# A change to a kernel

A Trainium2 kernel in raw Bass. Each change is traced through the code before it is run; then its result is given, and at the end why.

## The inputs

From the reference program:

~~~python
D_MODEL = 1024
BATCH = 1
SEQ = 128
DEPTH = 1
DEC_BATCH = 1
DEC_SEQ = 2048
PAST_LEN = 128
GRID_W = 64
D_MIX = D_MODEL
D_ATT = D_MIX // 2
D_CONV = D_MIX - D_ATT
HEAD_DIM = 64
V_DIM = 2 * HEAD_DIM
N_ATT_HEADS = D_ATT // V_DIM
CONV_W = 3
ROPE_FREQS = HEAD_DIM // 4
ROPE_BASE = 10000.0
Q_BLOCK = 128
EPS = 1e-6
SPLITS = (D_ATT, D_ATT, D_ATT, D_ATT, D_CONV, D_CONV, D_CONV, D_CONV)
D_IN = sum(SPLITS)
kernel_name = "hymba_diffattn_shortconv_dit_step"
_drawn_inputs = setup_inputs
def setup_inputs(seed: int = 0) -> dict:
    key = jax.random.key(seed)
    ks = jax.random.split(key, 20)
    f = jnp.float32
    nrm = lambda k, s, sc: jax.random.normal(k, s, f) * sc
    return {
        "x_prompt": nrm(ks[0], (BATCH, SEQ, D_MODEL), 1.0),
        "x_sample": nrm(ks[1], (DEC_BATCH, DEC_SEQ, D_MODEL), 1.0),
        "cache_k": nrm(ks[2], (DEC_BATCH, DEPTH, PAST_LEN, N_ATT_HEADS, 2, HEAD_DIM), 1.0),
        "cache_v": nrm(ks[3], (DEC_BATCH, DEPTH, PAST_LEN, N_ATT_HEADS, V_DIM), 1.0),
        "c": nrm(ks[4], (DEC_BATCH, D_MODEL), 1.0),
        "c_ctx": nrm(ks[5], (D_MODEL,), 1.0),
        "norm_w": 1.0 + nrm(ks[6], (DEPTH, D_MODEL), 0.02),
        "w_ada": nrm(ks[7], (DEPTH, D_MODEL, 3 * D_MODEL), 0.5 * D_MODEL ** -0.5),
        "b_ada": nrm(ks[8], (DEPTH, 3 * D_MODEL), 0.02),
        "w_in": nrm(ks[9], (DEPTH, D_MODEL, D_IN), D_MODEL ** -0.5),
        "q_norm_w": 1.0 + nrm(ks[10], (DEPTH, HEAD_DIM), 0.02),
        "k_norm_w": 1.0 + nrm(ks[11], (DEPTH, HEAD_DIM), 0.02),
        "lambda_q1": nrm(ks[12], (DEPTH, HEAD_DIM), 0.1),
        "lambda_k1": nrm(ks[13], (DEPTH, HEAD_DIM), 0.1),
        "lambda_q2": nrm(ks[14], (DEPTH, HEAD_DIM), 0.1),
        "lambda_k2": nrm(ks[15], (DEPTH, HEAD_DIM), 0.1),
        "subln_w": 1.0 + nrm(ks[16], (DEPTH, V_DIM), 0.02),
        "conv_w": nrm(ks[17], (DEPTH, CONV_W, D_CONV), CONV_W ** -0.5),
        "conv_b": nrm(ks[18], (DEPTH, D_CONV), 0.02),
        "w_out": nrm(ks[19], (DEPTH, D_MIX, D_MODEL), D_MIX ** -0.5),
    }
def setup_inputs(seed=0):
    import zlib
    import numpy as np
    out = dict(_drawn_inputs(seed))
    spreads = {}
    factors = {'cache_k': 8.0,
     'cache_v': 8.0,
     'norm_w': 2.843,
     'q_norm_w': 8.0,
     'k_norm_w': 2.739,
     'lambda_q1': 8.0,
     'lambda_k1': 4.597,
     'lambda_q2': 64.0,
     'lambda_k2': 8.0,
     'subln_w': 64.0,
     'conv_b': 26.682}
    for name, (base, spread) in spreads.items():
        noise = np.random.default_rng([zlib.crc32(name.encode()), seed]).standard_normal(out[name].shape)
        drawn = base * np.exp(spread * noise) if base else spread * noise
        out[name] = __import__('jax').numpy.asarray(drawn.astype(out[name].dtype))
    for name, factor in factors.items():
        out[name] = (out[name] * factor).astype(out[name].dtype)
    return out
~~~

## The kernel

This version passes the check below. Parts that the changes do not touch are left out, as marked.

~~~python
import math
from contextlib import ExitStack
import numpy as np
import concourse.bass as bass
from concourse import mybir
F32 = mybir.dt.float32
F32R = mybir.dt.float32r
ALU = mybir.AluOpType
ACT = mybir.ActivationFunctionType
AX = mybir.AxisListType
P = 128
D = 1024
DJ = D // P
SAMPLE, PROMPT, CACHE = 2048, 128, 128
T = SAMPLE + PROMPT
KEYS = SAMPLE + CACHE
KCOLS = KEYS + PROMPT
H = 4
HD = 64
N = 512
NG = -(-T // N)
GW = -(-T // (NG * 64)) * 64
GROUPS = [(g * GW, min(GW, T - g * GW)) for g in range(NG)]
TG = NG - 1
SPLIT = SAMPLE - GROUPS[TG][0]
XG = 256
XGROUPS = [(g * XG, XG) for g in range(SAMPLE // XG)] + [(SAMPLE, PROMPT)]
KT = KEYS // P
TILES = T // P
EPS = 1e-6
LAM_INIT = 0.8 - 0.6 * math.exp(-0.3 * 0)
BANKS = 5
# ... lines 33 to 35 left out
QT = SAMPLE // P
NORM_AT = {2: 0, 4: 1, 5: 2, 6: 3}
ITS = H * QT // 4
# ... lines 39 to 44 stand in the diff
        return
    eng.wait_ge(sem, value)
def hymba_layer(nc, a):
    spill = {}
    for name, shape in (("k", [H, 2, P, KCOLS]), ("q", [H, 2, P, T]), ("v", [H, P, KT + 1, 2, P]),
                        ("ga", [H, P, T]), ("cv", [H, 2, P, T]), ("att", [H, P, T])):
        spill[name] = nc.dram_tensor(f"spill_{name}", shape, F32, kind="Internal").ap()
    ctx = ExitStack()
    with ctx:
        def sb(name, shape, dt=F32, c=ctx):
            return c.enter_context(nc.sbuf_tensor(name, shape, dt))
        def sem(name):
            return ctx.enter_context(nc.semaphore(name))
        ps = ctx.enter_context(nc.psum_tensor("ps", [P, 8, N], F32))
        cst = sb("cst", [P, 3, P])
        ident, ones, blk = cst[:, 0], cst[:, 1], cst[:, 2]
        small = sb("small", [P, 67])
        norm_w, qk_w, subln = small[:, 0:8], small[:, 8:10], small[:, 10:11]
# ... lines 63 to 69 stand in the diff
        lamj = sb("lamj", [P, 2, HD])
        lamt = sb("lamt", [P, 6])
        lamc = sb("lamc", [P, 2])
        sublns = sb("sublns", [P, 1])
        qks = sb("qks", [P, 2])
        tick = sb("tick", [P, 1])
# ... lines 76 to 87 stand in the diff
            w = sb("w", [P, 5, 2, DJ, P], F32R, actx)
            raw = sb("raw", [P, 2, DJ, P], F32, actx)
            scr = sb("scr", [P, 8000], F32, actx)
        with ExitStack() as bctx:
# ... lines 92 to 98 left out
            atto = sb("atto", [P, 2, 2 * P], F32, bctx)
# ... lines 100 to 107 left out
        with ExitStack() as cctx:
# ... lines 109 to 115 left out
            crs = sb("crs", [P, 2, N], F32, cctx)
            cy = sb("cy", [P, 2, N], F32, cctx)
            sb("pad1", [P, 352], F32, cctx)
            mix = sb("mix", [P, 2, 2, DJ, N], F32R, cctx)
            xr = sb("xr", [P, 2, DJ, N], F32, cctx)
        xs = scr[:, 0:4096].rearrange("p (b j t) -> p b j t", b=2, j=DJ)
        xsq = scr[:, 4096:6144].rearrange("p (j t) -> p j t", j=DJ)
        xstd, xrstd = scr[:, 6144:6400], scr[:, 6400:6656]
        vraw = scr[:, 4352:4864]
        vhi, vlo = scr[:, 6656:7168], scr[:, 7168:7680]
        cosT, sinT = scr[:, 0:T], scr[:, T:2 * T]
        qsq, qhi, qlo = ([scr[:, 2 * T + (2 * i + b) * N:2 * T + (2 * i + b + 1) * N] for b in range(2)] for i in range(3))
        qrs, qzn, qt1, qt2 = ([qx[:, 2 * i + b] for b in range(2)] for i in range(4))
        sig = scr[:, 0:2 * N].rearrange("p (b n) -> p b n", b=2)
        gs, ccs, cc_, chi, clo = (scr[:, i * N:(i + 1) * N] for i in range(2, 7))
        ub = scr[:, 7 * N:7 * N + SAMPLE + 2]
        up = scr[:, 7 * N + SAMPLE + 2:7 * N + SAMPLE + 2 + PROMPT + 2]
        g0 = 7 * N + SAMPLE + PROMPT + 4
        gcb = scr[:, g0:g0 + T]
        def useq(tg):
            c0, n = GROUPS[tg]
# ... lines 137 to 143 stand in the diff
        s_raw2 = [sem(f"s_raw2{i}") for i in range(2)]
        s_craw = sem("s_craw")
        s_rope = sem("s_rope")
        stored = sem("stored")
# ... lines 148 to 151 left out
        sc_ready = sem("sc_ready")
        mod_mm = sem("mod_mm")
        mod_ch = sem("mod_ch")
        sq_ready = sem("sq_ready")
        sum_mm = sem("sum_mm")
        std_ready = sem("std_ready")
# ... lines 158 to 160 left out
        hhi_ready = sem("hhi_ready")
        hlo_ready = sem("hlo_ready")
        w_hi = sem("w_hi")
        w_lo = sem("w_lo")
        z_mm = sem("z_mm")
        z_used = sem("z_used")
        hi_ready = sem("hi_ready")
        lo_ready = sem("lo_ready")
# ... lines 169 to 206 left out
        pv_mm = sem("pv_mm")
        att_evac = sem("att_evac")
        att_stored = [sem(f"att_stored{i}") for i in range(2)]
# ... lines 210 to 231 left out
        XN = len(XGROUPS)
# ... lines 233 to 238 left out
        def r32(ap):
            return ap.bitcast(F32R)
        def v_tiles(g):
            return range(max(0, 2 * g - 3), 2 * g - 1) if g < XN else range(2 * g - 3, TILES)
        def trbank(g):
            cnt = TGROUPS[g][1]
            return ps[:, 5 + g % 2, 0:cnt * P] if g < 4 else ps[:, 4, 2 * P:(2 + cnt) * P]
        @block.sync
        def _(sp):
            def load_w(c, buf):
                sp.dma_start(raw[:, buf], a["w_in"][c]).then_inc(s_raw[buf], 16)
            sp.dma_start(cst[:], a["cst"]).then_inc(s_const, 16)
# ... lines 251 to 284 stand in the diff
            for g in range(1, XN + 1):
                if g + 1 < XN:
# ... lines 287 to 292 stand in the diff
                if g == XN:
                    sp.wait_ge(hlo_ready, XN)
                    sp.wait_ge(sum_mm, XN)
                    sp.dma_start(scr[:, 0:2 * T], a["rope"]).then_inc(s_rope, 16)
                for t in v_tiles(g):
                    sp.wait_ge(hi_ready, 2 + t + 1)
                    sp.wait_ge(z_used, t + 1)
                    for hl, src in ((0, vhi), (1, vlo)):
                        sp.dma_start(spill["v"][:, :, t if t < TILES - 1 else KT, hl, :].rearrange("h p e -> p h e"),
                                     src.rearrange("p (h e) -> p h e", h=H)).then_inc(stored, 16)
            sp.wait_ge(nv_ready, 1)
            sp.dma_start(a["new_v"], vraw).then_inc(aux_stored, 16)
            for h in range(H):
                for u in range(QK_UNITS):
                    c0, n = GROUPS[u % NG]
                    if u == 2:
                        sp.wait_ge(w_lo, 6 + 2 * h)
                        load_w(7 + 2 * h, 1)
                    if u == 7:
                        sp.wait_ge(w_lo, 7 + 2 * h)
                        load_w(8 + 2 * h, 0)
# ... lines 314 to 317 left out
                    dst = spill["k"] if u < NG else spill["q"]
                    for hl, src in ((0, qhi), (1, qlo)):
                        sp.dma_start(dst[h, hl, :, c0:c0 + n], src[u % 2][:, 0:n]).then_inc(q_stored[u % 2], 16)
# ... lines 321 to 427 left out
            def load_x(tg):
                c0, n = GROUPS[tg]
                par = tg % 2
                wait(sp, o_used, DJ * (tg - 1))
                sp.dma_start(xr[:, par, :, 0:n], a["xT"][:, :, c0:c0 + n]).then_inc(c_x[par], 16)
# ... lines 433 to 437 left out
            sp.wait_ge(pv_mm, NT - 2)
# ... lines 439 to 441 left out
            sp.wait_ge(pv_mm, NT)
            sp.wait_ge(aux_stored, 16 * (1 + H + H * NG + 1))
            for i in range(2):
                sp.wait_ge(att_stored[i], 16 * ITS)
# ... lines 446 to 455 left out
                    sp.dma_start(a["y"][o, :, c0:c0 + n], yo[:, o % 4, 0:n]).then_inc(o_st[o % 4], 16)
            for i in range(4):
# ... lines 458 to 465 stand in the diff
                b = u % 2
                if unit:
                    n = GROUPS[u % NG][1]
                    t1, t2 = qt1[b][:, 0:n], qt2[b][:, 0:n]
                    cols = slice(GROUPS[u % NG][0], GROUPS[u % NG][0] + n)
# ... lines 471 to 473 left out
                    wait(pool, q_hi, k - 1)
                    wait(pool, q_lo, k - 1)
                    pool.tensor_tensor(t1, qzn[b][:, 0:n], cosT[:, cols], ALU.mult).then_inc(p_t1, 1)
                    pool.wait_ge(sh_ready, k + 1)
                    pool.tensor_tensor(t2, t2, sinT[:, cols], ALU.mult).then_inc(p_t2, 1)
                    pool.wait_ge(p_t1, 1 + k + 1)
                    pool.wait_ge(p_t2, k + 1)
                    pool.tensor_tensor(t1, t1, t2, ALU.add).then_inc(zr_ready, 1)
                if lo:
                    n = GROUPS[(u - 1) % NG][1]
                    pool.wait_ge(q_hi, k)
                    if u > 2 or not isinstance(h, int) or h > 0:
# ... lines 486 to 498 left out
            def factors(n, t):
# ... lines 500 to 506 left out
                for c in (0, 2, 1):
                    k0, k1 = PIECES[c]
                    pool.tensor_tensor(e1[:, b, k0:k1], e1[:, b, k0:k1],
                                       stt[:, b, 7, 3 + c:4 + c].to_broadcast([P, k1 - k0]), ALU.mult)\
                        .then_inc(e1_done, 1)
                pool.tensor_tensor(e0[:, t, k0:k1], e0[:, t, k0:k1], stt[:, b, 7, 1:2].to_broadcast([P, k1 - k0]), ALU.mult)\
# ... lines 513 to 515 left out
                pool.tensor_tensor(e0[:, t, k0:k1], e0[:, t, k0:k1], e1[:, b, k0:k1], ALU.add).then_inc(a1_ready, 1)
            for t in range(4):
                factors(t, t)
            with pool.Fori(1, ITS) as it:
                for t in range(4):
# ... lines 521 to 535 stand in the diff
                mm.then_inc(z_mm, 1)
            pe.wait_ge(s_const, 48)
# ... lines 538 to 573 stand in the diff
                if u % NG == 0:
                    pe.wait_ge(w_lo, QKC + 2 * h + u // NG + 1)
                pe.wait_ge(z_used, QK0 + k - 4)
                passes(ps[:, (QK0 + u) % BANKS, 0:n], lambda l, j: w[:, 4 if u < NG else 0, l, j, :],
# ... lines 578 to 586 left out
            with pe.Fori(0, H) as f:
                for tg in range(NG):
                    c0, n = GROUPS[tg]
                    for s in range(CV):
                        if tg == 0:
                            pe.wait_ge(w_lo, CVC + CV * f + s + 1)
                        pe.wait_ge(z_used, CV0 + CV_UNITS * f + CV * tg + s - 4)
                        passes(ps[:, (CV0 + s) % BANKS, 0:n], lambda l, j: w[:, CV_SLOT[s], l, j, :],
                               lambda r, j: hT[:, r, j, c0:c0 + n])
            def prompt_scores():
                pe.wait_ge(s_p, 16 * (6 * H + 1))
                pe.wait_ge(exp_done, 4 * NT)
                for m in range(2 * H):
                    for ver in range(2):
                        mm = pe.matmul(ps[:, m // 4, (m % 4) * P:(m % 4 + 1) * P], qp[:, ver, m], kp[:, m],
                                       start=(ver == 0), stop=(ver == 1))
                mm.then_inc(pr_mm, 1)
            def prompt_transposes():
                pe.wait_ge(pr_v, 7)
                for h in range(H):
                    mm = pe.transpose(ps[:, 2, h * P:(h + 1) * P], ap_[:, h * P:(h + 1) * P], ident)
                mm.then_inc(pr_mm, 1)
            def prompt_product():
                pe.wait_ge(pr_v, 8)
                for h in range(H):
                    for i, (l, r) in enumerate(((0, 0), (0, 1), (1, 0))):
                        mm = pe.matmul(ps[:, 3, h * P:(h + 1) * P], vp[:, h, l], atp[:, r, h],
                                       start=(i == 0), stop=(i == 2))
                mm.then_inc(pr_mm, 1)
            def transposes(n, t, g):
                j0, cnt = TGROUPS[g]
# ... lines 618 to 621 left out
                for i in range(cnt):
                    mm = pe.transpose(trbank(g)[:, i * P:(i + 1) * P], e0[:, t, (j0 + i) * P:(j0 + i + 1) * P], ident)
                mm.then_inc(t_mm, 1)
            def product(b, half, part):
# ... lines 626 to 628 left out
                for i in range(cut[part], cut[part + 1]):
                    j, l, r = todo[i]
                    mm = pe.matmul(ps[:, 7, b * 2 * P:(b + 1) * 2 * P], vb[:, j, l], at[:, b, r, j, :],
# ... lines 632 to 634 left out
            def scores(it, t, out, m, k0, k1):
                for ver in range(2):
                    for c0 in range(k0, k1, N):
# ... lines 638 to 640 left out
                        mm = pe.matmul(out[:, c0 - k0:c1 - k0], qb[:, t, ver, m], keys, start=(ver == 0), stop=(ver == 1))
                return mm
            def step(it, t, sc=True, tr=True, tr_last=True, pv=True):
                n = 4 * it + t
                for p in range(4):
                    if sc:
# ... lines 647 to 651 left out
                        pair = ps[:, 2 * (p % 2):2 * (p % 2) + 2, :].rearrange("p c n -> p (c n)")
# ... lines 653 to 690 left out
            def csums(k, n):
                pe.wait_ge(c_sq, k + 1)
                wait(pe, c_std, k - 1)
                pe.matmul(ps[:, 6 + k % 2, 0:n], ones, csq[:, k % 2, 0:n], start=True, stop=True).then_inc(c_sum, 1)
            def out_half(tg, o, half):
                n = GROUPS[tg][1]
                k = DJ * tg + o
                if half == 0:
# ... lines 699 to 702 left out
                    wait(pe, o_used, k - 3)
# ... lines 704 to 706 left out
                for i, (l, r) in enumerate(((0, 0), (0, 1), (1, 0))):
                    for j in js:
                        mm = pe.matmul(ps[:, k % 4, 0:n], wo[:, o, l, j], mix[:, tg % 2, r, j, 0:n],
                                       start=(half == 0 and i == 0 and j == H),
                                       stop=(half == 1 and i == 2 and j == H - 1))
                if half:
                    mm.then_inc(o_mm, 1)
# ... lines 714 to 720 left out
                    out_half(tg, o, 1)
                    if o in NORM_AT and tg + 1 < NG:
                        csums(H * (tg + 1) + NORM_AT[o], GROUPS[tg + 1][1])
# ... lines 724 to 734 stand in the diff
            def v_hi(t):
                act.wait_ge(z_mm, t + 1)
                act.wait_ge(stored, 32 * (2 + t))
                act.activation(r32(vhi), ps[:, t % BANKS, :], ACT.Copy).then_inc(hi_ready, 1)
            def x_square(g):
# ... lines 740 to 758 stand in the diff
                wait(act, rstd_ready, g)
# ... lines 760 to 775 stand in the diff
                tiles = list(v_tiles(g))
                for t in tiles[:-1]:
                    v_hi(t)
                act.wait_ge(xn_ready, g + 1)
                if g == 0:
                    act.wait_ge(mod_ch, 3)
                for j in range(DJ):
                    hm = act.activation(xs[:, g % 2, j, 0:n], xs[:, g % 2, j, 0:n], ACT.Identity,
                                        scale=mult[:, j, v:v + 1], bias=mod[:, j, v:v + 1])
# ... lines 785 to 793 stand in the diff
            for t in v_tiles(XN):
                v_hi(t)
            act.wait_ge(stored, 32 * (2 + V_UNITS))
            act.wait_ge(aux_stored, 16)
            def qk_unit(h, u, sq=True, root=True, hi=True):
                k = QK_UNITS * h + u
                b = u % 2
                if sq:
                    n = GROUPS[u % NG][1]
                    act.wait_ge(z_mm, QK0 + k + 1)
                    act.wait_ge(sum_mm, XN + k - 1)
                    act.activation(qsq[b][:, 0:n], ps[:, (QK0 + u) % BANKS, 0:n], ACT.Square).then_inc(sq_ready, 1)
                if root:
                    n = GROUPS[(u - 1) % NG][1]
                    act.wait_ge(sum_mm, XN + k)
                    act.wait_ge(z_used, QK0 + k - 2)
                    act.activation(qrs[1 - b][:, 0:n], ps[:, 5 + (XN + u - 1) % 2, 0:n], ACT.Sqrt,
                                   scale=1.0 / HD, bias=eps[:]).then_inc(std_ready, 1)
# ... lines 812 to 853 left out
            def prompt_hi():
                act.wait_ge(pr_mm, 2)
                act.activation(atp[:, 0].rearrange("p h t -> p (h t)"), ps[:, 2, :], ACT.Copy).then_inc(pr_a, 1)
            def prompt_out():
                act.wait_ge(pr_mm, 3)
                act.activation(pro[:], ps[:, 3, :], ACT.Copy).then_inc(pr_a, 1)
                act.wait_ge(pr_a, 3)
                act.dma_start(spill["att"][:, :, SAMPLE:T].rearrange("h p t -> p h t"),
                              pro[:].rearrange("p (h t) -> p h t", h=H)).then_inc(aux_stored, 16)
            def wo_hi(n):
                act.wait_ge(c_raw[n % 2], 16 * (n // 2 + 1))
                act.activation(wo[:, n, 0], worw[:, n % 2], ACT.Copy).then_inc(c_whi, 1)
            def tr_hi(n, t, g):
                j0, cnt = TGROUPS[g]
                act.wait_ge(t_mm, 5 * n + g + 1)
                if g == 0 and t % 2 == 0:
                    wait(act, pv_mm, n - 2)
                act.activation(at[:, t // 2, 0, j0:j0 + cnt, (t % 2) * P:(t % 2 + 1) * P],
                               trbank(g).rearrange("p (j q) -> p j q", j=cnt), ACT.Copy).then_inc(t_hi, 1)
            def step(it, t, sc=True, tr=True, tr_last=True, out=True):
                n = 4 * it + t
# ... lines 875 to 894 stand in the diff
                        for mc in range(2):
                            dst = e0[:, t] if mc == 0 else e1[:, b]
                            em = act.activation(dst[:, SAMPLE:KEYS], ps[:, 4, mc * P:(mc + 1) * P], ACT.Exp,
# ... lines 898 to 900 left out
                    if sc:
                        act.wait_ge(mx_done, 4 * n + p + 1)
                        if p == 0:
                            wait(act, t_mm, 5 * (n - 3))
                        if p == 2:
                            wait(act, a_ready, 2 * (n - 1) - 1)
                        if p == 3:
                            wait(act, a1_ready, n - 1)
                        dst = e0[:, t] if m == 0 else e1[:, b]
                        act.activation(dst[:, c * 1024:(c + 1) * 1024],
                                       ps[:, 2 * c:2 * c + 2, :].rearrange("p c n -> p (c n)"), ACT.Exp,
                                       bias=stt[:, b, 0, 3 * m + c:3 * m + c + 1],
# ... lines 913 to 918 stand in the diff
                    act.wait_ge(d_done, n + 1)
                    act.activation(stt[:, b, 3, :], stt[:, b, 2, :], ACT.Exp).then_inc(f_done, 1)
            for it in range(3):
# ... lines 922 to 927 left out
            for n in range(NT, NT + S_OUT - 1):
                step(n // 4, n % 4, sc=False, tr=n < NT + S_TR, tr_last=n <= NT + S_TR,
# ... lines 930 to 945 left out
            def square(tg, h):
# ... lines 947 to 950 left out
                wait(act, c_sum, k - 1)
                act.activation(csq[:, k % 2, 0:n], atr[:, h, 0:n], ACT.Square).then_inc(c_sq, 1)
            def root(tg, h):
# ... lines 954 to 956 left out
                wait(act, c_y1, k - 1)
                act.activation(crs[:, k % 2, 0:n], ps[:, 6 + k % 2, 0:n], ACT.Sqrt, scale=1.0 / P, bias=eps[:])\
                    .then_inc(c_std, 1)
            def mix_hi(tg, h):
# ... lines 961 to 963 left out
                wait(act, o_mm, DJ * (tg - 1))
                act.activation(mix[:, tg % 2, 0, h, 0:n], cy[:, k % 2, 0:n], ACT.Copy).then_inc(c_hi, 1)
# ... lines 966 to 971 left out
                    if h >= 2:
                        mix_hi(tg, h - 2)
# ... lines 974 to 979 stand in the diff
            dve.tensor_scalar(sublns[:], subln, 1.0 - LAM_INIT, None, ALU.mult).then_inc(lam_ch, 1)
            dve.tensor_scalar(qks[:, 0:1], qk_w[:, 0:1], HD ** -0.5, None, ALU.mult).then_inc(lam_ch, 1)
            dve.tensor_copy(qks[:, 1:2], qk_w[:, 1:2]).then_inc(lam_ch, 1)
            dve.wait_ge(lam_e, 1)
            dve.tensor_tensor(lamt[:, 4:5], lamt[:, 3:4], lamt[:, 2:3], ALU.subtract).then_inc(lam_ch, 1)
            dve.wait_ge(lam_ch, 6)
# ... lines 986 to 994 stand in the diff
            def v_lo(t):
                dve.wait_ge(hi_ready, 2 + t + 1)
                dve.tensor_tensor(r32(vlo), ps[:, t % BANKS, :], vhi, ALU.subtract).then_inc(z_used, 1)
            def x_recip(g):
                n = XGROUPS[g][1]
# ... lines 1000 to 1028 stand in the diff
                dve.wait_ge(hhi_ready, g + 1)
                dve.tensor_tensor(hT[:, 1, :, c0:c0 + n], x, f32(hT[:, 0, :, c0:c0 + n]), ALU.subtract)\
# ... lines 1031 to 1040 stand in the diff
            dve.wait_ge(sum_mm, XN)
            dve.tensor_copy(vraw, ps[:, (TILES - 1) % BANKS, :]).then_inc(nv_ready, 1)
            v_lo(TILES - 1)
            dve.wait_ge(lam_ch, 7)
            def qk_unit(h, u):
# ... lines 1046 to 1050 left out
                dve.wait_ge(std_ready, XN + k + 1)
                dve.reciprocal(rs, rs).then_inc(rstd_ready, 1)
                dve.wait_ge(rstd_ready, XN + k + 1)
                wait(dve, p_t1, k)
                wait(dve, sh_ready, k - 1)
                dve.scalar_tensor_tensor(zn, ps[:, (QK0 + u) % BANKS, 0:n], qks[:, comp:comp + 1], rs,
                                         ALU.mult, ALU.mult).then_inc(z_used, 1)
                wait(dve, zr_ready, k)
# ... lines 1059 to 1171 left out
            def tr_lo(n, t, g):
                j0, cnt = TGROUPS[g]
                dve.wait_ge(t_hi, 5 * n + g + 1)
                cols = slice((t % 2) * P, (t % 2 + 1) * P)
# ... lines 1176 to 1304 left out
def _constants():
    blk = np.zeros((P, P), np.float32)
    blk[:HD, :HD] = blk[HD:, HD:] = 1.0
    return np.stack([np.eye(P, dtype=np.float32), np.ones((P, P), np.float32), blk], axis=1)
def kernel(**inputs):
# ... lines 1310 to 1312 left out
    def cols(v):
        return np.ascontiguousarray(v.reshape(-1, P).T)
    tokens = np.concatenate([x["x_sample"][0], x["x_prompt"][0]], axis=0)
    xT = tokens.T.reshape(DJ, P, T).transpose(1, 0, 2)
    w_in = x["w_in"][0].reshape(DJ, P, 32, P).transpose(2, 1, 0, 3)
    q0, k0, v0, ga0, cb0, cc0, ch0, gc0 = range(0, 32, 4)
# ... lines 1319 to 1323 left out
    small = np.concatenate([
        cols(x["norm_w"][0]), np.tile(x["q_norm_w"][0], 2)[:, None], np.tile(x["k_norm_w"][0], 2)[:, None],
# ... lines 1326 to 1356 left out
~~~

## The check

Each version is built for the chip and then run in the instruction-level simulator with its race detector on. The run must end, and the outputs must be finite and agree with the reference within bounds. A version can fail by a data race, a semaphore race, a deadlock, NaN or inf, wrong values, a read of memory that it has not written, or a refusal by the build. The simulator fills memory that was never written with NaN and refuses most reads of bytes that still belong to an earlier tile.

## Change 1, to the kernel above

~~~diff
--- before.py
+++ after.py
@@ -39,6 +39,8 @@
 TGROUPS = [(0, 4), (4, 4), (8, 4), (12, 4), (16, 1)]
 PIECES = [(0, 1024), (1024, SAMPLE), (SAMPLE, KEYS)]
 S_COMB, S_TR, S_PV, S_OUT = 2, 3, 5, 7
+GATES = [(0, 3), (3, 3), (6, 2)]
+G0 = T - 3 * P
 NT = H * QT
 def wait(eng, sem, value):
     if isinstance(value, int) and value <= 0:
@@ -63,7 +65,9 @@
         taps, b_ada = small[:, 11:27], small[:, 27:51]
         c_in = small[:, 51:67]
         eps = sb("eps", [P, 1])
-        sc = sb("sc", [P, DJ, 2])
+        sc = sb("sc", [P, DJ, 32])
+        sel = sb("sel", [P, 2])
+        modg = sb("modg", [P, 3 * P])
         mod = sb("mod", [P, 24, 2])
         mult = sb("mult", [P, DJ, 2])
         lamv = sb("lamv", [P, 4, HD])
@@ -76,12 +80,13 @@
         cw = sb("cw", [P, 4])
         with ExitStack() as actx:
             with ExitStack() as mctx:
-                sb("pad", [P, 2 * DJ * T - 24 * P - 2 * DJ * P], F32, mctx)
+                wad = sb("wad", [P, 4, 4, DJ, P], F32, mctx)
                 raw2 = sb("raw2", [P, 2, DJ, P], F32, mctx)
-                modr = sb("modr", [P, 24 * P], F32, mctx)
+                modr = sb("modr", [P, 16 * P], F32, mctx)
+                craw = sb("craw", [P, 2, H * P], F32, mctx)
+            with ExitStack() as gctx:
+                wga = sb("wga", [P, 2, DJ, T], F32, gctx)
             hT = sb("hT", [P, 2, DJ, T], F32R, actx)
-            with ExitStack() as wctx:
-                wad = sb("wad", [P, 2, 4, DJ, P], F32, wctx)
             with ExitStack() as qctx:
                 sb("pad2", [P, 2, 2, DJ, P], F32, qctx)
                 qx = sb("qx", [P, 8, N], F32, qctx)
@@ -137,7 +142,15 @@
             return [(ub, c0, slice(0, n))] if tg < TG else [(ub, c0, slice(0, SPLIT)), (up, 0, slice(SPLIT, n))]
         s_const = sem("s_const")
         s_x = [sem(f"s_x{i}") for i in range(2)]
-        s_wada = [sem(f"s_wada{i}") for i in range(2)]
+        s_wada = [sem(f"s_wada{i}") for i in range(4)]
+        s_gate = [sem(f"s_gate{i}") for i in range(2)]
+        sc_zero = sem("sc_zero")
+        sel_ready = sem("sel_ready")
+        gate_mm = sem("gate_mm")
+        gate_cp = sem("gate_cp")
+        gate_tr = sem("gate_tr")
+        sq_part = sem("sq_part")
+        sq_sum = sem("sq_sum")
         s_raw = [sem(f"s_raw{i}") for i in range(2)]
         mod_cp = sem("mod_cp")
         mod_tr = sem("mod_tr")
@@ -251,34 +264,41 @@
             sp.dma_start(small[:], a["small"]).then_inc(s_const, 16)
             sp.dma_start(lamv[:], a["lam"]).then_inc(s_const, 16)
             def load_ada(hf):
-                wait(sp, mod_mm, hf - 1)
-                sp.dma_start(wad[:, hf % 2], a["w_ada"][4 * hf:4 * hf + 4].rearrange("n p j c -> p n j c"))\
-                    .then_inc(s_wada[hf % 2], 16)
+                sp.dma_start(wad[:, hf], a["w_ada"][4 * hf:4 * hf + 4].rearrange("n p j c -> p n j c"))\
+                    .then_inc(s_wada[hf], 16)
+            def load_gate(i):
+                n0, cnt = GATES[i]
+                for k in range(cnt):
+                    sp.dma_start(wga[:, i % 2, :, G0 + k * P:G0 + (k + 1) * P], a["w_ada"][16 + n0 + k])\
+                        .then_inc(s_gate[i % 2], 16)
+            sp.dma_start(xs[:, 0], a["xT"][:, :, 0:XG]).then_inc(s_x[0], 16)
             load_ada(0)
-            sp.dma_start(vraw.rearrange("p (h t) -> p h t", h=H),
+            sp.dma_start(craw[:, 0].rearrange("p (h t) -> p h t", h=H),
                          a["cache_k"].rearrange("h p t -> p h t")).then_inc(s_craw, 16)
+            sp.dma_start(xs[:, 1], a["xT"][:, :, XG:2 * XG]).then_inc(s_x[1], 16)
             load_ada(1)
-            sp.dma_start(xs[:, 0], a["xT"][:, :, 0:XG]).then_inc(s_x[0], 16)
+            sp.dma_start(craw[:, 1], a["cache_v"]).then_inc(s_craw, 16)
+            load_ada(2)
+            load_w(0, 0)
+            load_w(1, 1)
+            for i in range(2):
+                sp.dma_start(raw2[:, i], a["w_in"][2 + i]).then_inc(s_raw2[i], 16)
+            load_ada(3)
             sp.wait_ge(hi_ready, 1)
             sp.wait_ge(lo_ready, 1)
             for hl, src in ((0, vhi), (1, vlo)):
                 sp.dma_start(spill["k"][:, hl, :, T:KCOLS].rearrange("h p t -> p h t"),
                              src.rearrange("p (h t) -> p h t", h=H)).then_inc(stored, 16)
-            sp.dma_start(vraw, a["cache_v"]).then_inc(s_craw, 16)
-            load_ada(2)
             sp.wait_ge(hi_ready, 2)
             sp.wait_ge(lo_ready, 2)
             for hl, src in ((0, vhi), (1, vlo)):
                 sp.dma_start(spill["v"][:, :, KT - 1, hl, :].rearrange("h p e -> p h e"),
                              src.rearrange("p (h e) -> p h e", h=H)).then_inc(stored, 16)
-            load_ada(3)
-            sp.dma_start(xs[:, 1], a["xT"][:, :, XG:2 * XG]).then_inc(s_x[1], 16)
-            load_w(0, 0)
-            load_w(1, 1)
-            load_ada(4)
-            for i in range(2):
-                sp.dma_start(raw2[:, i], a["w_in"][2 + i]).then_inc(s_raw2[i], 16)
-            load_ada(5)
+            sp.wait_ge(mod_cp, 4)
+            sp.wait_ge(mod_tr, 4)
+            sp.wait_ge(w_lo, 4)
+            load_gate(0)
+            load_gate(1)
             for c in range(4, 6):
                 sp.wait_ge(w_lo, c - 3)
                 load_w(c, c % 2)
@@ -287,6 +307,9 @@
                     c0, n = XGROUPS[g + 1]
                     sp.wait_ge(hlo_ready, g)
                     sp.dma_start(xs[:, (g + 1) % 2, :, 0:n], a["xT"][:, :, c0:c0 + n]).then_inc(s_x[(g + 1) % 2], 16)
+                if g == 2:
+                    sp.wait_ge(gate_mm, 1)
+                    load_gate(2)
                 if g == 4:
                     sp.wait_ge(w_lo, 5)
                     load_w(6, 0)
@@ -458,8 +481,19 @@
                 sp.wait_ge(o_st[i], 16 * 2 * NG)
         @block.gpsimd
         def _(pool):
+            pool.memset(sc[:], 0.0).then_inc(sc_zero, 1)
             pool.memset(eps[:], EPS).then_inc(zr_ready, 1)
             pool.memset(lamc[:, 0:1], 1.0).then_inc(p_t1, 1)
+            def fold_squares(g):
+                n = XGROUPS[g][1]
+                pool.wait_ge(sq_ready, g + 1)
+                pool.tensor_tensor(xsq[:, 0:4, 0:n], xsq[:, 0:4, 0:n], xsq[:, 4:8, 0:n], ALU.add).then_inc(sq_part, 1)
+                pool.wait_ge(sq_part, 2 * g + 1)
+                pool.tensor_tensor(xsq[:, 0:2, 0:n], xsq[:, 0:2, 0:n], xsq[:, 2:4, 0:n], ALU.add).then_inc(sq_part, 1)
+                pool.wait_ge(sq_part, 2 * g + 2)
+                pool.tensor_tensor(xsq[:, 0, 0:n], xsq[:, 0, 0:n], xsq[:, 1, 0:n], ALU.add).then_inc(sq_sum, 1)
+            for g in range(XN):
+                fold_squares(g)
             pool.wait_ge(s_rope, 16)
             def qk_unit(h, u, unit=True, lo=True):
                 k = QK_UNITS * h + u
@@ -521,15 +555,16 @@
                     factors(4 * it + t, t)
         @block.tensor
         def _(pe):
-            def sums(k, n, lhsT, parts, bank):
-                pe.wait_ge(sq_ready, k + 1)
-                wait(pe, std_ready, k - 1)
-                for j, part in enumerate(parts):
-                    mm = pe.matmul(ps[:, bank, 0:n], lhsT, part, start=(j == 0), stop=(j == len(parts) - 1))
-                mm.then_inc(sum_mm, 1)
-            def passes(out, slot_of, rhs_of):
+            def x_sums(g):
+                n = XGROUPS[g][1]
+                pe.wait_ge(sq_sum, g + 1)
+                wait(pe, std_ready, g - 1)
+                pe.matmul(ps[:, 5 + g % 2, 0:n], ones, xsq[:, 0, 0:n], start=True, stop=True).then_inc(sum_mm, 1)
+            def passes(out, slot_of, rhs_of, parts=None, ready=0):
                 todo = [(0, 0), (0, 1), (1, 0)]
                 for i, (l, r) in enumerate(todo):
+                    if parts and i in (0, 2):
+                        pe.wait_ge(parts[i // 2], ready)
                     for j in range(DJ):
                         mm = pe.matmul(out, slot_of(l, j), rhs_of(r, j),
                                        start=(i == 0 and j == 0), stop=(i == 2 and j == DJ - 1))
@@ -538,36 +573,55 @@
             def mod_turn(hf):
                 pe.wait_ge(mod_cp, hf + 1)
                 for i in range(4 * hf, 4 * hf + 4):
-                    mm = pe.transpose(ps[:, 7, 2 * i:2 * i + 2], modr[0:2, i * P:(i + 1) * P], ident[0:2, 0:2])
+                    mm = pe.matmul(ps[:, 7, 2 * i:2 * i + 2], modr[:, i * P:(i + 1) * P], sel[:], start=True, stop=True)
                 mm.then_inc(mod_tr, 1)
+            def columns(out, rhs_of):
+                for j in range(DJ):
+                    q = 32 * (j % 4)
+                    mm = pe.matmul(out[q:q + 32], sc[:, j], rhs_of(j), start=(j < 4), stop=(j >= 4))
+                return mm
+            def gate_chunk(i):
+                cnt = GATES[i][1]
+                pe.wait_ge(s_gate[i % 2], 16 * (cnt + 3 * (i // 2)))
+                pe.wait_ge(mod_ch, 3 + i if i else 1)
+                columns(ps[:, 7, 0:cnt * P], lambda j: wga[:, i % 2, j, G0:G0 + cnt * P]).then_inc(gate_mm, 1)
+            def gate_turn(i):
+                n0, cnt = GATES[i]
+                pe.wait_ge(gate_cp, i + 1)
+                for k in range(cnt):
+                    mm = pe.matmul(ps[:, 7, 2 * (n0 + k):2 * (n0 + k) + 2], modg[:, k * P:(k + 1) * P], sel[:],
+                                   start=True, stop=True)
+                mm.then_inc(gate_tr, 1)
             pe.wait_ge(sc_ready, 1)
-            for hf in range(6):
-                pe.wait_ge(s_wada[hf % 2], 16 * (hf // 2 + 1))
-                wait(pe, mod_cp, hf - 4)
-                for j in range(DJ):
-                    mm = pe.matmul(ps[0:2, hf % BANKS, :], sc[:, j], wad[:, hf % 2, :, j, :],
-                                   start=(j == 0), stop=(j == DJ - 1))
-                mm.then_inc(mod_mm, 1)
+            pe.wait_ge(sel_ready, 1)
+            for hf in range(4):
+                pe.wait_ge(s_wada[hf], 16)
+                columns(ps[:, hf, :], lambda j: wad[:, hf, :, j, :]).then_inc(mod_mm, 1)
                 if hf > 0:
                     mod_turn(hf - 1)
-                if hf == 3:
-                    sums(0, XG, ones, [xsq[:, j, :] for j in range(DJ)], 5)
-            mod_turn(5)
-            sums(1, XG, ones, [xsq[:, j, :] for j in range(DJ)], 6)
+                if 1 <= hf <= 2:
+                    x_sums(hf - 1)
+            mod_turn(3)
             for g in range(XN):
-                pe.wait_ge(hlo_ready, g + 1)
                 if g == 0:
                     pe.wait_ge(w_lo, 4)
                 for t in range(2 * g, min(2 * g + 2, TILES)):
                     wait(pe, z_used, t - 4)
                     passes(ps[:, t % BANKS, :], lambda l, j: hT[:, l, j, t * P:(t + 1) * P],
-                           lambda r, j: w[:, 0:4, r, j, :])
+                           lambda r, j: w[:, 0:4, r, j, :], (hhi_ready, hlo_ready) if t == 2 * g else None, g + 1)
                     if t == 2 * g and g + 2 < XN:
-                        n = XGROUPS[g + 2][1]
-                        sums(g + 2, n, ones, [xsq[:, j, 0:n] for j in range(DJ)], 5 + g % 2)
+                        x_sums(g + 2)
+                    if 1 <= g <= 3:
+                        if t == 2 * g:
+                            gate_chunk(g - 1)
+                        else:
+                            gate_turn(g - 1)
             def qk_sums(k, u):
                 n = GROUPS[u % NG][1]
-                sums(XN + k, n, blk, [qsq[u % 2][:, 0:n]], 5 + (XN + u) % 2)
+                pe.wait_ge(sq_ready, XN + k + 1)
+                wait(pe, std_ready, XN + k - 1)
+                pe.matmul(ps[:, 5 + (XN + u) % 2, 0:n], blk, qsq[u % 2][:, 0:n], start=True, stop=True)\
+                    .then_inc(sum_mm, 1)
             def qk_unit(h, u, last=True):
                 c0, n = GROUPS[u % NG]
                 k = QK_UNITS * h + u
@@ -724,11 +778,10 @@
         @block.scalar
         def _(act):
             act.wait_ge(s_const, 48)
-            act.activation(sc[:].rearrange("p j v -> p (j v)"), c_in, ACT.Silu).then_inc(sc_ready, 1)
+            act.wait_ge(sc_zero, 1)
+            act.activation(sc[:, :, 0:2], c_in.rearrange("p (j v) -> p j v", v=2), ACT.Silu).then_inc(sc_ready, 1)
             act.wait_ge(lam_ch, 2)
             act.activation(lamt[:, 2:4], lamt[:, 0:2], ACT.Exp).then_inc(lam_e, 1)
-            act.wait_ge(s_craw, 16)
-            act.activation(r32(vhi), vraw, ACT.Copy).then_inc(hi_ready, 1)
             def w_split(c, buf, slot, ordinal):
                 act.wait_ge(s_raw[buf], 16 * ordinal)
                 act.activation(w[:, slot, 0], raw[:, buf], ACT.Copy).then_inc(w_hi, 1)
@@ -740,19 +793,15 @@
                 n = XGROUPS[g][1]
                 act.wait_ge(s_x[g % 2], 16 * (g // 2 + 1))
                 wait(act, sum_mm, g)
-                if g == 0:
-                    act.wait_ge(lo_ready, 2)
                 act.activation(xsq[:, :, 0:n], xs[:, g % 2, :, 0:n], ACT.Square).then_inc(sq_ready, 1)
             def mod_copy(hf):
                 act.wait_ge(mod_mm, hf + 1)
-                act.activation(modr[0:2, hf * N:(hf + 1) * N], ps[0:2, hf % BANKS, :], ACT.Copy).then_inc(mod_cp, 1)
-            act.wait_ge(s_craw, 32)
-            act.wait_ge(stored, 32)
-            act.activation(r32(vhi), vraw, ACT.Copy).then_inc(hi_ready, 1)
-            mod_copy(0)
-            x_square(0)
-            for hf in range(1, 4):
-                mod_copy(hf)
+                act.activation(modr[:, hf * N:(hf + 1) * N], ps[:, hf, :], ACT.Copy).then_inc(mod_cp, 1)
+            def gate_copy(i):
+                n0, cnt = GATES[i]
+                act.wait_ge(gate_mm, i + 1)
+                wait(act, gate_tr, i)
+                act.activation(modg[:, 0:cnt * P], ps[:, 7, 0:cnt * P], ACT.Copy).then_inc(gate_cp, 1)
             def x_root(g):
                 n = XGROUPS[g][1]
                 act.wait_ge(sum_mm, g + 1)
@@ -760,16 +809,25 @@
                 act.activation(xstd[:, 0:n], ps[:, 5 + g % 2, 0:n], ACT.Sqrt, scale=1.0 / D, bias=eps[:])\
                     .then_inc(std_ready, 1)
             act.wait_ge(zr_ready, 1)
+            x_square(0)
+            act.wait_ge(s_craw, 16)
+            act.activation(r32(vhi), craw[:, 0], ACT.Copy).then_inc(hi_ready, 1)
+            mod_copy(0)
+            mod_copy(1)
             x_root(0)
             x_square(1)
-            mod_copy(4)
-            mod_copy(5)
+            mod_copy(2)
+            x_root(1)
+            act.wait_ge(s_craw, 32)
+            act.wait_ge(stored, 32)
+            act.activation(r32(vhi), craw[:, 1], ACT.Copy).then_inc(hi_ready, 1)
             for c in range(4):
                 if c < 2:
                     w_split(c, c, c, 1)
                 else:
                     act.wait_ge(s_raw2[c - 2], 16)
                     act.activation(w[:, c, 0], raw2[:, c - 2], ACT.Copy).then_inc(w_hi, 1)
+            mod_copy(3)
             for g in range(XN):
                 c0, n = XGROUPS[g]
                 v = 0 if c0 < SAMPLE else 1
@@ -785,9 +843,11 @@
                 hm.then_inc(h32_ready, 1)
                 if 0 < g < XN - 1:
                     x_square(g + 1)
+                if 2 <= g <= 4:
+                    gate_copy(g - 2)
                 for t in tiles[-1:]:
                     v_hi(t)
-                if g + 1 < XN:
+                if 0 < g < XN - 1:
                     x_root(g + 1)
                 if g == 1:
                     w_split(4, 0, 4, 2)
@@ -875,20 +935,6 @@
                 b = t % 2
                 for p in range(4):
                     m, c = p // 2, p % 2
-                    if out and p == 0:
-                        pb = 1 if t == 1 else 0
-                        pair = 2 * it - (3 if t == 1 else 2)
-                        act.wait_ge(pv_mm, n - S_PV)
-                        wait(act, att_stored[pb], 16 * (it - (2 if t == 1 else 1)))
-                        act.activation(atto[:, pb], ps[:, 7, pb * 2 * P:(pb + 1) * 2 * P], ACT.Copy).then_inc(att_evac, 1)
-                        act.wait_ge(att_evac, pair + 1)
-                        u = it - (2 if t == 1 else 1)
-                        q0 = (u % 4) * (4 * P) + pb * 2 * P
-                        if isinstance(it, int):
-                            dst = spill["att"][u // 4, :, q0:q0 + 2 * P]
-                        else:
-                            dst = spill["att"][bass.ds(u // 4, 1), :, bass.ds(q0, 2 * P)].rearrange("o p t -> (o p) t")
-                        act.dma_start(dst, atto[:, pb]).then_inc(att_stored[pb], 16)
                     if sc and p == 3:
                         act.wait_ge(mxc_done, n + 1)
                         wait(act, a_ready, 2 * (n - 1))
@@ -913,6 +959,20 @@
                                        accum_out=stt[:, b, 1, 3 * m + c:3 * m + c + 1]).then_inc(exp_done, 1)
                     if p == 0 and tr_last:
                         tr_hi(n - 1 - S_TR, (t - 1 - S_TR) % 4, 4)
+                    if out and p == 0:
+                        pb = 1 if t == 1 else 0
+                        pair = 2 * it - (3 if t == 1 else 2)
+                        act.wait_ge(pv_mm, n - S_PV)
+                        wait(act, att_stored[pb], 16 * (it - (2 if t == 1 else 1)))
+                        act.activation(atto[:, pb], ps[:, 7, pb * 2 * P:(pb + 1) * 2 * P], ACT.Copy).then_inc(att_evac, 1)
+                        act.wait_ge(att_evac, pair + 1)
+                        u = it - (2 if t == 1 else 1)
+                        q0 = (u % 4) * (4 * P) + pb * 2 * P
+                        if isinstance(it, int):
+                            dst = spill["att"][u // 4, :, q0:q0 + 2 * P]
+                        else:
+                            dst = spill["att"][bass.ds(u // 4, 1), :, bass.ds(q0, 2 * P)].rearrange("o p t -> (o p) t")
+                        act.dma_start(dst, atto[:, pb]).then_inc(att_stored[pb], 16)
                     if tr:
                         tr_hi(n - S_TR, (t - S_TR) % 4, p)
                 if sc:
@@ -974,6 +1034,8 @@
         @block.vector
         def _(dve):
             dve.wait_ge(s_const, 48)
+            dve.tensor_reduce(sel[:], ident.rearrange("p (g c) -> p c g", g=4)[:, 0:2], AX.X, ALU.add)\
+                .then_inc(sel_ready, 1)
             for i in range(2):
                 dve.tensor_tensor_reduce(lamj[:, i], lamv[:, 2 * i], lamv[:, 2 * i + 1], 1.0, 0.0, ALU.mult, ALU.add,
                                          lamt[:, i:i + 1]).then_inc(lam_ch, 1)
@@ -986,9 +1048,8 @@
             dve.tensor_scalar(lamc[:, 1:2], lamt[:, 4:5], -LAM_INIT, None, ALU.add).then_inc(lam_ch, 1)
             def cache_lo(i):
                 dve.wait_ge(hi_ready, i + 1)
-                dve.tensor_tensor(r32(vlo), vraw, vhi, ALU.subtract).then_inc(lo_ready, 1)
+                dve.tensor_tensor(r32(vlo), craw[:, i], vhi, ALU.subtract).then_inc(lo_ready, 1)
             cache_lo(0)
-            cache_lo(1)
             def w_split(c, buf, slot, src=raw):
                 dve.wait_ge(w_hi, c + 1)
                 dve.tensor_tensor(w[:, slot, 1], src[:, buf], f32(w[:, slot, 0]), ALU.subtract).then_inc(w_lo, 1)
@@ -1000,29 +1061,43 @@
                 dve.wait_ge(std_ready, g + 1)
                 wait(dve, xn_ready, g)
                 dve.reciprocal(xrstd[:, 0:n], xstd[:, 0:n]).then_inc(rstd_ready, 1)
-            dve.wait_ge(s_x[0], 16)
-            x_recip(0)
-            for g in range(XN):
+            def normalize(g):
                 n = XGROUPS[g][1]
-                tiles = list(v_tiles(g))
+                x_recip(g)
                 dve.wait_ge(rstd_ready, g + 1)
                 x = xs[:, g % 2, :, 0:n]
                 dve.tensor_tensor(x, x, xrstd[:, 0:n].rearrange("p (o t) -> p o t", o=1).to_broadcast([P, DJ, n]),
                                   ALU.mult).then_inc(xn_ready, 1)
+            def gate_add(i):
+                n0, cnt = GATES[i]
+                dve.wait_ge(gate_tr, i + 1)
+                cols = slice(16 + n0, 16 + n0 + cnt)
+                dve.tensor_tensor(mod[:, cols], ps[:, 7, 2 * n0:2 * (n0 + cnt)].rearrange("p (n v) -> p n v", v=2),
+                                  b_ada[:, cols].rearrange("p (n o) -> p n o", o=1).to_broadcast([P, cnt, 2]), ALU.add)\
+                    .then_inc(mod_ch, 1)
+            dve.wait_ge(s_x[0], 16)
+            for g in range(XN):
+                n = XGROUPS[g][1]
+                tiles = list(v_tiles(g))
+                x = xs[:, g % 2, :, 0:n]
+                if g != 1:
+                    normalize(g)
                 for t in tiles[:-1]:
                     v_lo(t)
                 if g == 0:
-                    dve.wait_ge(mod_tr, 6)
-                    dve.tensor_tensor(mod[:], ps[:, 7, 0:48].rearrange("p (n v) -> p n v", v=2),
-                                      b_ada.rearrange("p (n o) -> p n o", o=1).to_broadcast([P, 24, 2]), ALU.add)\
+                    normalize(1)
+                    cache_lo(1)
+                    for c in range(4):
+                        w_split(c, c % 2, c, raw if c < 2 else raw2)
+                    dve.wait_ge(mod_tr, 4)
+                    dve.tensor_tensor(mod[:, 0:16], ps[:, 7, 0:32].rearrange("p (n v) -> p n v", v=2),
+                                      b_ada[:, 0:16].rearrange("p (n o) -> p n o", o=1).to_broadcast([P, 16, 2]), ALU.add)\
                         .then_inc(mod_ch, 1)
                     dve.wait_ge(mod_ch, 1)
                     dve.tensor_scalar(mult[:], mod[:, 8:16], 1.0, None, ALU.add).then_inc(mod_ch, 1)
                     dve.wait_ge(mod_ch, 2)
                     dve.tensor_tensor(mult[:], mult[:], norm_w.rearrange("p (n o) -> p n o", o=1).to_broadcast([P, DJ, 2]),
                                       ALU.mult).then_inc(mod_ch, 1)
-                    for c in range(4):
-                        w_split(c, c % 2, c, raw if c < 2 else raw2)
                 dve.wait_ge(h32_ready, g + 1)
                 c0 = XGROUPS[g][0]
                 dve.tensor_copy(hT[:, 0, :, c0:c0 + n], x).then_inc(hhi_ready, 1)
@@ -1031,10 +1106,10 @@
                     .then_inc(hlo_ready, 1)
                 for t in tiles[-1:]:
                     v_lo(t)
-                if g + 1 < XN:
-                    x_recip(g + 1)
                 if g == 1:
                     w_split(4, 0, 4)
+                if 2 <= g <= 4:
+                    gate_add(g - 2)
             v_lo(TILES - 2)
             dve.wait_ge(z_mm, TILES)
             dve.wait_ge(hi_ready, 2 + TILES)
~~~

### Trace

1. Hunks in order.
 - GATES, G0 = 2176 - 384 = 1792 are added.
 - sc widens to [P, DJ, 32]; sel and modg are new.
 - wad (4 slots), raw2, modr, craw now lie under hT, and wga is an alias of hT.
 - New semaphores: s_wada x4, s_gate x2, sc_zero, sel_ready, gate_*, sq_part, sq_sum.
 - The sync queue's loads are reordered, with gate loads added and load_gate(2) at g == 2.
 - Pool gains a memset of sc and fold_squares.
 - PE gains x_sums, columns, gate_chunk, gate_turn and split waits in passes; banks 0-3, 5, 6, 7.
 - Scalar's prologue is reordered and gains gate_copy; atto's evacuation moves later in the step.
 - Vector gains sel and gate_add, and normalize(1) and w_split move earlier.

2. Aliased space. hT is 2*8*2176 = 34816 floats per partition. wad takes 0..16384, raw2 ..18432, modr ..20480, craw ..21504, so all fit inside hT's range. Does hT's first write meet live bytes? DVE at g = 0 waits `mod_tr, 4`, which follows mod_cp 4 and mod_mm 4, so wad and modr are consumed. Its own w_split(0..3) and cache_lo(1) precede the add whose mod_ch 1 it then waits for, and w_hi 4 covers scalar's raw2 reads. Closed. Removing the old wad under w also frees w slots 0-3, so scalar's early w_split has no wad to clobber.

3. wga. Chunks use columns 1792..2175 of each j row in slot i % 2. Slot 0 rows overlap wad, raw2; slot 1 row 0 is 19200..19584 (modr) and row 1 is 21376..21760 (end of craw). The loads wait `mod_cp, 4`, `mod_tr, 4`, `w_lo, 4`. The fourth w_lo follows cache_lo(1) on DVE, and hi_ready 2 precedes it, so craw is dead too. hT groups 0..6 reach column 1791; group 7 begins at 1792. DVE's gate_add(2) at g = 4 waits gate_tr 3, behind every gate matmul. Closed.

4. Gate semaphores. s_gate[0] receives 3 DMAs (48), then 2 more (80) after gate_mm 1. PE waits 16*3 for i = 0 and 16*(2+3) = 80 for i = 2. s_gate[1] waits 48. Each wait takes the full total in flight, so several DMAs on one semaphore are harmless there.

5. columns and sel. Each j writes 32 rows at q = 32*(j % 4). j = 0..3 carry start, each in its own quadrant; j = 4..7 accumulate. The Trainium skill's PSUM page says a first matmul clears bits per bank and quadrant, so no group clears another. sel[p, c] is 1 where p % 32 == c, since ident is viewed as 4 groups of 32 and reduced. The matmul modr.T @ sel therefore adds the four partial rows. sc is zeroed by Pool before Silu via sc_zero, so the other 30 rows are zero. Values hold.

6. Bank 7. gate_chunk(0) overwrites columns 0..383 after mod_ch 1, when DVE has read columns 0..31. gate_chunk(1) waits mod_ch 4, which is gate_add(0); chunk 2 waits 5. gate_turn waits gate_cp. Ordered.

7. Deadlock in the prologue?
 - PE hf = 0, 1 need s_const, wad, sc and sel. mod_turn(0) needs mod_cp 1; x_sums(0) needs sq_sum 1 from x_square(0), issued before mod_copy(0) on scalar.
 - x_root(0) then waits sum_mm 1, and mod_copy(2) waits PE hf = 2, which follows.
 - x_root(1) sits behind x_sums(1). hi_ready 2 waits stored 32, from the sync queue after lo_ready 1, given by cache_lo(0).
 - Middle trip g = 2: scalar's x_square(3) precedes gate_copy(0); PE loop 1 does t = 2, x_sums(3), gate_chunk(0), t = 3, gate_turn(0). No cycle.
 - Last: x_sums(8) runs in PE loop 6 and x_root(8) in scalar g = 7.

8. xsq folding. x_square(g) waits sum_mm g, so the earlier folded row was read. Each Pool step waits the previous sq_part (2g+1, 2g+2), then sq_sum. All operands are SBUF, legal for Pool.

9. Cache loads. The old queue issued the second cache load after `lo_ready, 1`, so only one craw DMA could be outstanding at a time. The new queue issues `craw[:, 0]` with `.then_inc(s_craw, 16)`, then xs[1] and load_ada(1), then `craw[:, 1]` with `.then_inc(s_craw, 16)`. Is there a wait between the two? None: load_ada lost its `wait(sp, mod_mm, hf - 1)`, and the first printed wait after them is `hi_ready, 1`.

10. The consumer is `act.wait_ge(s_craw, 16)` followed by a read of craw[:, 0]. With both DMAs in flight the value 16 can be reached as, say, 10 engine completions of the first plus 6 of the second. The Trainium skill's DMA page states that two DMAs in flight sharing one semaphore let such a wait pass before the earlier one has landed, and that DMAs through one queue are not completion-ordered. Could another wait gate the second DMA? `s_const, 48` and x_square's `s_x[0]` on scalar do not hold the sync queue. The second wait, 32, is the full total and is sound. The first is ambiguous.

11. Neighbours. wad has four semaphores, xs two, raw2 two, so each of those waits counts a single DMA. DVE's cache_lo(0) depends on hi_ready 1 and so inherits the ambiguous wait. The moved atto evacuation keeps its pv_mm and att_stored waits; some surrounding lines are left out.

12. Forecast. Aliasing, bank 7, wad and gate counts close. The unresolved fault is s_craw: two ungated DMAs increment it while a wait for 16 stands. It is structural in the issued program, independent of data, and it arises in the prologue before any output. The detector should report a wait that different increments can meet; a race on craw[:, 0] is the same fault seen from the memory side.

Verdict before the run: it fails with a semaphore race (chance of passing: 8 in 100).

### Result

The version failed with a semaphore race.

~~~text
SemaphoreRace: Activation (I-5662) waits for semaphore $122 s_craw >= 16, which can be met by SP (I-57) (incremented it to 16) and also by SP (I-60) (incremented it to 32): on hardware the wait may pass after either.
~~~

## Trying a fix

Steps 9 and 10 found this fault. The message's Activation wait for $122 `s_craw` >= 16 is the one before the copy of `craw[:, 0]`; SP (I-57) and SP (I-60) are the ungated loads of `cache_k` and `cache_v`. Each load needs its own semaphore, which keeps both early.

~~~diff
--- before.py
+++ after.py
@@ -156,5 +156,5 @@
         mod_tr = sem("mod_tr")
         s_raw2 = [sem(f"s_raw2{i}") for i in range(2)]
-        s_craw = sem("s_craw")
+        s_craw = [sem(f"s_craw{i}") for i in range(2)]
         s_rope = sem("s_rope")
         stored = sem("stored")
@@ -275,8 +275,8 @@
             load_ada(0)
             sp.dma_start(craw[:, 0].rearrange("p (h t) -> p h t", h=H),
-                         a["cache_k"].rearrange("h p t -> p h t")).then_inc(s_craw, 16)
+                         a["cache_k"].rearrange("h p t -> p h t")).then_inc(s_craw[0], 16)
             sp.dma_start(xs[:, 1], a["xT"][:, :, XG:2 * XG]).then_inc(s_x[1], 16)
             load_ada(1)
-            sp.dma_start(craw[:, 1], a["cache_v"]).then_inc(s_craw, 16)
+            sp.dma_start(craw[:, 1], a["cache_v"]).then_inc(s_craw[1], 16)
             load_ada(2)
             load_w(0, 0)
@@ -811,5 +811,5 @@
             act.wait_ge(zr_ready, 1)
             x_square(0)
-            act.wait_ge(s_craw, 16)
+            act.wait_ge(s_craw[0], 16)
             act.activation(r32(vhi), craw[:, 0], ACT.Copy).then_inc(hi_ready, 1)
             mod_copy(0)
@@ -819,5 +819,5 @@
             mod_copy(2)
             x_root(1)
-            act.wait_ge(s_craw, 32)
+            act.wait_ge(s_craw[1], 16)
             act.wait_ge(stored, 32)
             act.activation(r32(vhi), craw[:, 1], ACT.Copy).then_inc(hi_ready, 1)
~~~

Each cache wait now counts the 16 increments of one DMA, so neither can be met by the other load. `cache_lo` still follows through `hi_ready`. One more semaphore is needed, which should fit. The other printed prologue loads either have their own semaphore or are waited for in full. The remaining risk is a second fault hidden behind this one, perhaps in the gate chunks or the moved `atto` evacuation, where some lines are left out. Chance of passing: 84 in 100.

The patched version passed the check.

The run confirms that one semaphore per cache load cures the race; nothing was run on a chip. No order is added and the hoist stays, at the price of one semaphore. "Each load needs its own semaphore" is too strong: a wait before the second load would also do. The `s_raw` and `s_x` semaphores are shared with later loads, which are issued behind waits on the use of the earlier ones.

## Why change 1 failed

The kernel before the change was protected by order. Its second cache load came after `sp.wait_ge(lo_ready, 1)`, which itself follows the consumer of the first load.

The Trainium skill's DMA page gives the rule: up to 16 engines finish independently. An increment not counted by a wait is safe when ordered after it, or after those that it counted. The second load had neither order.

The page reports stale partitions read on trn2 in such a case. Here stale `craw[:, 0]` would enter `vhi` and the spilled keys (not run).

The trace in hindsight. Steps 9 and 10 decided it. Recounted: `hT` 34816 floats, slot-1 row 1 of `wga` at 21376..21760, gate waits of 48, 48 and 80. One reason in step 9 does not carry: the wait that `load_ada` lost returned at once for `hf` 1, where its value is 0. The gate that went is the pair of waits on `hi_ready, 1` and `lo_ready, 1`, which now stand after the second load. The patched version keeps every aliased buffer, the bank 7 order, the `columns` matmuls and the prologue order unchanged, so its pass settles those doubts of steps 2 to 8 for the simulator. Step 11's "each of those waits counts a single DMA" is false of `xs`: `x_square` waits for `16 * (g // 2 + 1)`, which counts several loads from `g` 2 on. Those waits are sound because each later load is issued behind `hlo_ready`. Step 11's remark that the moved `atto` evacuation keeps its waits can be read in the diff; whether the move is safe rests partly on left-out lines, and the patched version passed with it.

To carry over. When a change hoists a DMA past the wait that kept it behind an earlier DMA on the same semaphore, check every wait for less than the new total in flight: it may be met by either DMA.
